# A change to a kernel

A Trainium2 kernel in raw Bass. Each change is traced through the code before it is run; then its result is given, and at the end why.

## The inputs

From the reference program:

~~~python
D_MODEL = 1024
BATCH = 1
SEQ = 256
DEPTH = 2
GRID_W = 64
CTX_LEN = 256
BLOCK = 128
EPS = 1e-6
ROPE_THETA = 10000.0
A_HEADS = 8
A_KV_HEADS = 2
A_HEAD_DIM = 128
A_Q = A_HEADS * A_HEAD_DIM
A_KV = A_KV_HEADS * A_HEAD_DIM
B_WIDTH = 512
B_CONV = 31
EVEN_IN = A_Q + 2 * A_KV + 2 * B_WIDTH
EVEN_OUT = A_Q + B_WIDTH
C_HEADS = 16
C_KV_HEADS = 2
C_HEAD_DIM = 64
C_WINDOW = 128
C_Q = C_HEADS * C_HEAD_DIM
C_KV = C_KV_HEADS * C_HEAD_DIM
D_INNER = 1024
D_HEAD_DIM = 64
D_HEADS = D_INNER // D_HEAD_DIM
D_STATE = 128
D_GROUPS = 2
D_CONV = 5
D_CHUNK = 128
D_XBC = D_INNER + 2 * D_GROUPS * D_STATE
ODD_CTX_LO = C_Q
ODD_CTX_HI = C_Q + 2 * C_KV + D_XBC + 2 * D_HEADS
ODD_IN = ODD_CTX_HI + D_INNER
ODD_OUT = C_Q + D_INNER
FFN_HIDDEN = -(-8 * D_MODEL // (3 * 256)) * 256
kernel_name = 'hybrid_prefix_diffusion_trunk'
~~~

The reference program's inputs, by name, type and shape:

~~~text
x: float32 [1, 256, 1024]
c: float32 [1, 1024]
ctx: float32 [1, 256, 1024]
c_ctx: float32 [1024]
mod_w: float32 [2, 1024, 6144]
mod_b: float32 [2, 6144]
norm1_g: float32 [2, 1024]
norm2_g: float32 [2, 1024]
ffn_w_in: float32 [2, 1024, 5632]
ffn_w_out: float32 [2, 2816, 1024]
ev_w_in: float32 [1, 1024, 2560]
ev_w_out: float32 [1, 1536, 1024]
ev_q_g: float32 [1, 128]
ev_k_g: float32 [1, 128]
ev_dw_w: float32 [1, 31, 512]
ev_dw_b: float32 [1, 512]
ev_cn_g: float32 [1, 512]
ev_cn_b: float32 [1, 512]
od_w_in: float32 [1, 1024, 3872]
od_w_out: float32 [1, 2048, 1024]
od_q_g: float32 [1, 64]
od_k_g: float32 [1, 64]
od_sink: float32 [1, 16]
od_conv_w: float32 [1, 5, 1536]
od_conv_b: float32 [1, 1536]
od_dt_bias: float32 [1, 2, 16]
od_A_log: float32 [1, 2, 16]
od_D: float32 [1, 16]
od_gnorm_g: float32 [1, 1024]
~~~

## The kernel

This version passes the check below. Parts that the changes do not touch are left out, as marked.

~~~python
import math
from contextlib import ExitStack
import numpy as np
import concourse.bass as bass
from concourse import mybir
F32 = mybir.dt.float32
F32R = mybir.dt.float32r
BF16 = mybir.dt.bfloat16
ALU = mybir.AluOpType
ACT = mybir.ActivationFunctionType
AX = mybir.AxisListType
P = 128
D = 1024
KD = D // P
LAT = 256
CTX = 256
T = LAT + CTX
TT = T // P
LT = LAT // P
DEPTH = 2
# ... lines 21 to 32 left out
BC = 256
RAW_SLOTS = 4
# ... lines 35 to 92 left out
DWB, CNG, CNB, CVB, GNG, CVEC, AQG, AKG, CQG, CKG, CVW = 128, 132, 136, 140, 152, 160, 176, 177, 178, 179, 180
DWW = 240
VEC_N = 364
SH1, SC1, G1, SH2, SC2, G2 = 0, 8, 16, 24, 32, 40
class Chain:
    def __init__(self, eng, sem):
        self.eng, self.sem, self.n = eng, sem, 0
    def mark(self, ins):
        ins.then_inc(self.sem, 1)
        self.n += 1
        return self.n
    def need(self, count):
        self.eng.wait_ge(self.sem, count)
# ... lines 106 to 109 left out
def build_trunk(nc, a, out):
    with ExitStack() as ctx:
# ... lines 112 to 130 left out
        Hhi = view("Hhi", [KD, T], r_h, F32R)
        Hlo = view("Hlo", [KD, T], r_h + KD * T * 4, F32R)
# ... lines 133 to 136 left out
        raw = view("raw", [RAW_SLOTS, 2048], r_raw)
        w_hi = view("w_hi", [2, 2048], r_split, F32R)
        w_lo = view("w_lo", [2, 2048], r_split + 16384, F32R)
        const = view("const", [CONST_N], r_const)
        modc = view("modc", [512], region(2048))
        vec = view("vec", [VEC_N], region(VEC_N * 4))
        cvec = view("cvec", [KD, 32], region(1024))
        mod = view("mod", [DEPTH, 48, 2], region(768))
        gain = view("gain", [4, KD, 2], region(256))
# ... lines 146 to 148 left out
        sm, smC = view("sm", [3, 8], r_sm), view("smC", [3, 8, 2], r_sm)
# ... lines 150 to 152 left out
        epsc = view("epsc", [1], region(32))
# ... lines 154 to 156 left out
        vrow = view("vrow", [3, P], r_big)
        x_rms = view("x_rms", [KD, T], r_h + KD * T * 4)
        n_h = view("n_h", [4, T], r_misc)
# ... lines 160 to 167 left out
        ptap = view("ptap", [T], r_big + 20480)
# ... lines 169 to 218 left out
        def cst(name, lo=0, hi=None, p0=0, p1=P):
            s, n = CONST_COLS[name]
            return const[p0:p1, s + lo:s + (n if hi is None else hi)]
        acc = psum("acc", [P, 4, 512])
        pmod = psum("pmod", [P, 512])
        p5 = psum("p5", [P, 512])
        p67 = psum("p67", [P, 2, 512])
        p6, p7 = p67[:, 0, :], p67[:, 1, :]
# ... lines 227 to 229 left out
        S = {}
        def s(name):
            if name not in S:
                S[name] = sem(name)
            return S[name]
        raw_loaded = [s(f"raw_loaded{i}") for i in range(RAW_SLOTS)]
        hi_split, lo_split, block_done = s("hi_split"), s("lo_split"), s("block_done")
# ... lines 237 to 255 left out
        for n, (_, src, col) in enumerate(blocksA):
# ... lines 257 to 284 left out
        for n, (kind, src, col) in enumerate(blocksC):
# ... lines 286 to 299 left out
        w_raw = [r for r, i in enumerate(stream) if i[0] == "w"]
# ... lines 301 to 303 left out
        def raw_block(r, kt, cols=BC):
            return raw[:, r % RAW_SLOTS, 0:kt * cols].rearrange("p (k n) -> p k n", k=kt)
        def split_block(w, kt, cols=BC):
            return [x[:, w % 2, 0:kt * cols].rearrange("p (k n) -> p k n", k=kt) for x in (w_hi, w_lo)]
        block = ctx.enter_context(nc.Block())
        fold = lambda x: x.rearrange("l (f p) -> (l f) p", p=P)
        VECTORS = [
            (1, CVEC - 128, 8, fold(a["c"])), (1, CVEC - 120, 8, a["c_ctx"].rearrange("(f p) -> f p", p=P)),
# ... lines 312 to 318 left out
        def small_rows(eng, part):
            for slot, r0, n, src in VECTORS[part::2]:
                eng.dma_start(vrow[r0:r0 + n, slot, :], src).then_inc(s("small_loaded"), 16)
            r0, name = ((CQG, "od_q_g"), (CKG, "od_k_g"))[part]
            for half in range(2):
                eng.dma_start(vrow[r0 - 128:r0 - 127, 1, half * C_HD:(half + 1) * C_HD], a[name])\
# ... lines 325 to 334 stand in the diff
                last = r - RAW_SLOTS
                if last in m_index:
                    sp.wait_ge(mod_used, m_index[last] + 1)
                else:
                    sp.wait_ge(lo_split, w_index[last] + 1)
            def load(r):
                item = stream[r]
                free(r)
                if item[0] == "mod":
                    _, l, j, k = item
                    sp.dma_start(raw[:, r % RAW_SLOTS, :],
                                 a["mod_w"][l, k * P:(k + 1) * P, j * MOD_COLS:(j + 1) * MOD_COLS])\
                        .then_inc(raw_loaded[r % RAW_SLOTS], 16)
                else:
                    _, src, k0, kt, col, cols = item
                    sp.dma_start(raw_block(r, kt, cols), src[:, k0:k0 + kt, col:col + cols])\
                        .then_inc(raw_loaded[r % RAW_SLOTS], 16)
            def load_loop(r, w, times, where):
                with sp.Fori(0, times) as it:
                    for q in range(4):
                        sp.wait_ge(lo_split, at(w + q - RAW_SLOTS + 1, it, 4))
                        src, kt = where(q, it)
                        sp.dma_start(raw_block(r + q, kt), src).then_inc(raw_loaded[(r + q) % RAW_SLOTS], 16)
            def load_ffn(l):
                r, w = FF[l]
                for half, nt in enumerate(HALF):
                    t0 = sum(HALF[:half])
                    alone = 1 - half
                    if alone:
# ... lines 364 to 369 left out
                        if l == 0:
                            sp.wait_ge(mod_used, 4 * KD)
                            sp.wait_ge(lo_split, w)
# ... lines 373 to 389 left out
            for r in range(FF[0][0]):
                if r == KD + 2:
                    first = sum(CONST_COLS["spread"])
                    sp.dma_start(const[:, first:], a["const"][:, first:]).then_inc(s("tables_loaded"), 16)
# ... lines 394 to 405 left out
            for half in range(2):
                for c in range(LT):
                    sp.wait_ge(*((s("out_first"), c + 1) if half == 0 else (s(f"out_ready{c}"), 1)))
                    cols = slice(512 * half, 512 * half + 512)
                    sp.dma_start(out[0, c * P:(c + 1) * P, cols], otile[:, c, cols]).then_inc(s("out_stored"), 16)
            sp.wait_ge(s("out_stored"), 16 * 2 * LT)
        def splitters(eng, kind):
            def split(w, it=None):
                r = w_raw[w]
                kt, cols = (8, BC) if it is not None else (stream[r][3], stream[r][5])
                n = kt * cols
                if kind == "hi":
                    eng.wait_ge(raw_loaded[r % RAW_SLOTS], at(16 * (r // RAW_SLOTS + 1), it, 16))
                    if w >= 2:
                        eng.wait_ge(block_done, at(w - 1, it, 4))
                    nc.scalar.activation(w_hi[:, w % 2, 0:n], raw[:, r % RAW_SLOTS, 0:n], ACT.Copy).then_inc(hi_split, 1)
                else:
                    eng.wait_ge(hi_split, at(w + 1, it, 4))
                    nc.vector.tensor_tensor(w_lo[:, w % 2, 0:n], raw[:, r % RAW_SLOTS, 0:n],
                                            w_hi[:, w % 2, 0:n].bitcast(F32), ALU.subtract).then_inc(lo_split, 1)
# ... lines 426 to 446 left out
        for kind, _, _ in blocksA:
# ... lines 448 to 463 left out
        for kind, _, _ in blocksC:
            who = {"x": "act", "dt": "act", "kv": "act", "q": "act", "z": "act"}[kind]
            reads[who] += 1
            C_READS.append((who, reads[who]))
        after_C_in = dict(reads)
        reads["dve"] += 4
        ffn_reads()
        @block.gpsimd
# ... lines 472 to 485 stand in the diff
            pool.wait_ge(s("pads_C"), 2)
            for i in range(8, XBC_T):
                pool.wait_ge(read_act, C_READS[x_block(i // 2)][1])
                o, src = conv_C(i)
                z = ptapC[:, 0:2, :] if i < 10 else ptapC[:, 0, :]
                step(nc.gpsimd.tensor_scalar(o, src(0), cvw(0, i), vec[:, CVB + i:CVB + i + 1], ALU.mult, ALU.add))
                for tap in range(1, S_CONV):
                    step(nc.gpsimd.tensor_scalar(z, src(tap), cvw(tap, i), 0.0, ALU.mult, ALU.add))
                    ins = nc.gpsimd.tensor_tensor(o, o, z, ALU.add)
# ... lines 495 to 498 left out
            pool.wait_ge(block_done, C_OUT)
            pool.wait_ge(s("da_ready"), 1)
            for k, (b, c, d) in enumerate(SEG):
# ... lines 502 to 513 left out
        @block.scalar
        def _(act):
            step = Chain(act, s("act_step"))
            split = splitters(act, "hi")
            A = nc.scalar.activation
# ... lines 519 to 528 stand in the diff
                elif n:
                    act.wait_ge(read_dve, updates + f // 2 + 1)
                if f >= 2:
                    act.wait_ge(s("ss_mm"), KD * n + f - 1)
                A(n_sq[:, f % 2, 0:t], X[:, f, 0:t], ACT.Square).then_inc(s("sq_ready"), 1)
            for f in range(1, KD, 2):
                act.wait_ge(s("xT_done"), f + 1)
                A(X[:, f, :], acc[:, f % 4, :], ACT.Copy).then_inc(s("xT_act"), 1)
                act.wait_ge(s("xT_dve"), f // 2 + 1)
# ... lines 538 to 543 stand in the diff
                A(n_rt[0:used, :], p5[0:used, 0:P], ACT.Sqrt, scale=1.0 / D, bias=epsc[0:used, 0:1])\
                    .then_inc(s("rt_ready"), 1)
            def norm(n, t, block):
                root(n, t)
                split(block)
                l, sh = n // 2, (SH1, SH2)[n % 2]
                for f in range(KD):
                    act.wait_ge(s("h_ready"), KD * n + f + 1)
                    for v in range(t // LAT):
                        cols = slice(v * LAT, (v + 1) * LAT)
# ... lines 554 to 566 stand in the diff
                if kind == "g":
                    A(sgate[:, n:n + 2, :], acc[:, lo:lo + 2, :], ACT.Sigmoid).then_inc(read_act, 1)
                if kind in ("k", "q"):
                    if nk >= 2:
                        act.wait_ge(s("aux_done"), nk - 1)
                    if nk == 0:
                        act.wait_ge(s("h_lo"), KD)
                    step(A(sqA[:, nk % 2, :, :], acc[:, lo:lo + 2, :], ACT.Square))
                    g0 = AKG if kind == "k" else AQG
                    A(QK[:, 2 * nk:2 * nk + 2, :], acc[:, lo:lo + 2, :], ACT.Copy,
                      scale=vec[:, g0:g0 + 1]).then_inc(read_act, 1)
                    nk += 1
                if nk == 2 and kind == "q":
                    act.wait_ge(s("aux_done"), 1)
                    for h in range(A_KV):
                        A(krt[:, h, :], (p5, p7)[h][:, :], ACT.Sqrt, scale=1.0 / A_HD, bias=epsc[:, 0:1])\
                            .then_inc(s("krt_ready"), 1)
            act.wait_ge(s("qrow_T"), 1)
            A(qsc[:, :, :], p5[:, 0:64].rearrange("p (t h) -> p t h", t=TT), ACT.Sqrt, scale=1.0 / A_HD,
              bias=epsc[:, 0:1]).then_inc(s("qsc_root"), 1)
            def attention(layer, units, O_hi, tile_units, pr, prT, nk_of, qcol, at_end, sink=None, between=None):
                n0 = layer * 32
                def out_hi(tile):
                    act.wait_ge(s("pv_done"), n0 + tile_units * (tile + 1))
                    w = tile_units * P if layer == 0 else LAT
                    A(O_hi[:, tile, 0:w], po[tile % 2][:, 0:w], ACT.Copy).then_inc(s("o_hi"), 1)
                def exp(u):
# ... lines 594 to 598 left out
                    A(pr[:, u % 3, c0 * P:T], sbank[u % 3][:, c0 * P:T], ACT.Exp, scale=qcol(u),
                      bias=sm[:, u % 3, 1:2], accum_out=sm[:, u % 3, 2:3]).then_inc(s("exp_done"), 1)
                    if sink is not None:
                        A(sm[:, u % 3, 3:4], sink(u), ACT.Exp, bias=sm[:, u % 3, 1:2]).then_inc(s("sink_done"), 1)
# ... lines 603 to 613 left out
            def copy_T(u, n, nk_of, prT):
# ... lines 615 to 618 left out
                A(prT[:, u % 2, 0:w], acc[:, 2 + u % 2, 0:w], ACT.Copy).then_inc(s("pT_copied"), 1)
# ... lines 620 to 625 left out
            def conv_activation():
                split(A_OUT + 1)
                act.wait_ge(s("var_mm"), BT)
                A(l_rt[:, :], pmod[:, :], ACT.Sqrt, scale=1.0 / B_WIDTH, bias=epsc[:, 0:1]).then_inc(s("lrt_ready"), 1)
                for n, i in enumerate(CONV_ORDER):
# ... lines 631 to 634 left out
                    step(A(yz[:, i % 2, :], yc[:, i, :], ACT.Silu, scale=vec[:, CNG + i:CNG + i + 1],
                           bias=vec[:, CNB + i:CNB + i + 1]))
                    A(hid_hi[:, 8 + i, :], yz[:, i % 2, :], ACT.Copy).then_inc(s("mixA_hi"), 1)
# ... lines 638 to 651 left out
            def ffn(l, t):
                w = FF[l][1]
                for half, nt in enumerate(HALF):
                    def gate(w, q, it, pair, per):
                        split(w + q + 2, it)
                        act.wait_ge(block_done, at(w + q + 1, it, 4))
                        act.wait_ge(read_dve, at(FFN_READS[l][2 * half]["dve"] + pair, it, per))
                        A(f_gate[:, :, 0:t], acc[:, 0:2, 0:t], ACT.Silu).then_inc(read_act, 1)
                    def up(w, q, it, pair, per, hcol):
                        split(w + q + 2, it)
                        act.wait_ge(read_dve, at(FFN_READS[l][2 * half]["dve"] + pair + 1, it, per))
                        A(hcol, f_h[:, :, 0:t], ACT.Copy).then_inc(s("hid_hi_done"), 1)
# ... lines 664 to 688 left out
            def silu_xc(tiles_):
                for i in tiles_:
                    act.wait_ge(s("conv_C_dve") if i < 8 else s("conv_C_pool"), i + 1 if i < 8 else i - 7)
                    o = XC[:, i, :] if i < 10 else Cc[:, i - 10, :]
                    A(o, o, ACT.Silu).then_inc(s("xc_ready"), 1)
            def xs_copy(k):
                act.wait_ge(s("xsT_done"), k + 1)
                A(xs_half(k), XS_BANK[k][:, :].rearrange("p (b n) -> p b n", b=2), ACT.Copy).then_inc(s("xs_act"), 1)
            for n, (kind, _, _) in enumerate(blocksC):
                if n:
                    split(w + n + 1)
                lo = 2 * (n % 2)
# ... lines 701 to 717 left out
                act.wait_ge(block_done, w + n + 1)
                if kind == "x":
# ... lines 720 to 730 left out
                    else:
                        A(XB[:, 10:12, 0, 2:2 + LAT], acc[:, lo:lo + 2, 0:LAT], ACT.Copy).then_inc(read_act, 1)
                elif kind == "dt":
                    A(dtT[0:32, :], acc[0:32, lo, :], ACT.Copy).then_inc(read_act, 1)
                elif kind == "kv":
                    step(A(sqK, acc[:, lo, :].rearrange("p (s t) -> p s t", s=2), ACT.Square))
                    step(A(Kc[:, :], acc[:, lo, :], ACT.Copy, scale=vec[:, CKG:CKG + 1]))
                    A(vT[:, :], acc[:, lo + 1, :], ACT.Copy).then_inc(read_act, 1)
                elif kind == "q":
# ... lines 740 to 744 left out
                    if nq == 0:
# ... lines 746 to 749 left out
                        A(Vc[:, :, :], pmod[:, :].rearrange("p (t n) -> p t n", t=TT), ACT.Copy).then_inc(s("v_ready"), 1)
# ... lines 751 to 756 left out
                elif kind == "z":
                    f = 2 * (n - 12)
                    A(Z[:, f:f + 2, :], acc[:, lo:lo + 2, 0:LAT], ACT.Silu).then_inc(read_act, 1)
            for k in range(4):
                act.wait_ge(s("xw_used"), (2, 2, 5, 5)[k])
                A(state[:, k // 2 * 2, k % 2, :], stbank[k // 2 * 4 + k % 2], ACT.Copy).then_inc(s("state_act"), 1)
# ... lines 763 to 779 left out
            A(qsc[:, 0:LT, :], qsc[:, 0:LT, :], ACT.Sqrt, scale=1.0 / C_HD, bias=epsc[:, 0:1]).then_inc(s("qsc_root"), 1)
            act.wait_ge(s("ssy_mm"), KD)
            A(yrs[:, :], pmod[:, 0:LAT], ACT.Sqrt, scale=1.0 / S_INNER, bias=epsc[:, 0:1]).then_inc(s("yrt_ready"), 1)
            def gated_hi(p):
                if 1 <= p <= 4:
                    for f in (2 * p - 2, 2 * p - 1):
                        act.wait_ge(s("yn_C"), f + 1)
                        A(mixC_hi[:, 8 + f, :], yN[:, f, :], ACT.Copy).then_inc(s("mixC_hi_done"), 1)
            def exp_pair(p):
# ... lines 789 to 792 left out
                for e in range(2):
                    h = 2 * tile + e
                    A(probC[:, p % 3, e, :], acc[:, 2 * (p % 2) + e, :], ACT.Exp, scale=qsc[:, t, h:h + 1],
                      bias=smC[:, p % 3, 1, e:e + 1], accum_out=smC[:, p % 3, 2, e:e + 1]).then_inc(s("expC_done"), 1)
                act.wait_ge(s("skC_ready"), p + 1)
                A(smC[:, p % 3, 3, :], smC[:, p % 3, 7, :], ACT.Exp).then_inc(s("sinkC_done"), 1)
            def out_hi_C(tile):
                act.wait_ge(s("pvC_done"), 2 * tile + 2)
                A(mixC_hi[:, tile, :], p5[:, 0:LAT], ACT.Copy).then_inc(s("o_hi"), 1)
            exp_pair(0)
            for p in range(PAIRS):
# ... lines 804 to 808 left out
                A(probTC[:, p % 2, :, :], p67[:, :, :], ACT.Copy).then_inc(s("pTC_copied"), 1)
# ... lines 810 to 812 left out
            split(C_OUT + 1)
# ... lines 814 to 818 left out
            A(otile[:, 1, 512:1024], OUT_BANK[1][1][:, :], ACT.Copy).then_inc(s("out_ready1"), 1)
        @block.vector
        def _(dve):
            step = Chain(dve, s("dve_step"))
            split = splitters(dve, "lo")
# ... lines 824 to 843 stand in the diff
                norm_of = {0: (2 * l, SC1, N1G), 2: (2 * l + 1, SC2, N2G)}.get(j)
                if norm_of:
                    k, sc, g0 = norm_of
                    for v in range(2):
                        step(V_.scalar_tensor_tensor(out=gain[:, k, :, v], in0=mod[:, l, sc:sc + KD, v], scalar=1.0,
                                                     in1=vec[:, g0 + KD * l:g0 + KD * (l + 1)], op0=ALU.add,
                                                     op1=ALU.mult))
                V_.memset(ysum[:, 0:1], 0.0).then_inc(s("mod_ready"), 1)
            def scaled(f, t, o):
                return V_.tensor_tensor(o, X[:, f, 0:t], p6[:, 0:t], ALU.mult)
            def inverse_root(n, t):
                used = 32 * (t // P)
# ... lines 856 to 869 stand in the diff
                def gained(f):
                    for v, cols in halves:
                        ins = V_.scalar_tensor_tensor(out=n_h[:, f % 4, cols], in0=X[:, f, cols],
                                                      scalar=gain[:, n, f, v:v + 1], in1=p6[:, cols], op0=ALU.mult,
                                                      op1=ALU.mult)
                    ins.then_inc(s("h_ready"), 1)
                def low(f):
                    dve.wait_ge(s("h_hi"), KD * n + f + 1)
                    for v, cols in halves:
                        ins = V_.scalar_tensor_tensor(out=Hlo[:, f, cols], in0=n_h[:, f % 4, cols],
                                                      scalar=mod[:, l, sh + f, v:v + 1], in1=Hhi[:, f, cols].bitcast(F32),
                                                      op0=ALU.add, op1=ALU.subtract)
                    ins.then_inc(s("h_lo"), 1)
                inverse_root(n, t)
                gained(0)
                for f in range(KD):
                    if f + 1 < KD:
                        gained(f + 1)
                    low(f)
                    if f == 3:
# ... lines 890 to 910 stand in the diff
                V_.tensor_tensor(out2, out2, tmp, ALU.add).then_inc(s("rope_done"), 1)
            def both(x):
                return x.unsqueeze(1).to_broadcast([P, 2, LAT])
            taps = [(tap, 2 * half + i) for half in range(BT // 2) for tap in range(B_CONV) for i in range(2)]
            tile_count, count = {}, [0]
            def conv_taps(n):
                for _ in range(min(n, len(taps))):
                    tap, i = taps.pop(0)
                    y = Y[:, i, :].rearrange("p (s t) -> p s t", s=2)
                    if tap == 0:
                        ins = V_.tensor_scalar(y, U[:, i, :, 0:LAT], vec[:, DWW + i:DWW + i + 1],
                                               vec[:, DWB + i:DWB + i + 1], ALU.mult, ALU.add)
                    else:
                        dve.wait_ge(s("conv_dve"), tile_count[i])
                        col = vec[:, DWW + tap * BT + i:DWW + tap * BT + i + 1]
                        ins = V_.scalar_tensor_tensor(out=y, in0=U[:, i, :, tap:tap + LAT], scalar=col, in1=y,
                                                      op0=ALU.mult, op1=ALU.add)
# ... lines 928 to 930 left out
            def conv_input(n):
                i0, lo = 2 * (n // 2), 2 * (n % 2)
                dve.wait_ge(block_done, n + 1)
# ... lines 934 to 948 left out
                V_.tensor_tensor(QK[:, h, :], QK[:, h, :], krt[:, h, :], ALU.mult).then_inc(s("k_scaled"), 1)
            dve.wait_ge(s("pads_A"), 1)
            for n in range(len(blocksA)):
                if n and blocksA[n - 1][0] == "a":
                    conv_input(n - 1)
# ... lines 954 to 960 stand in the diff
                    rope_tile(n - 6)
                if n in (7, 8):
                    scale_key(n - 7)
                conv_taps(TAPS[n][1])
            dve.wait_ge(s("aux_done"), 5)
            V_.tensor_copy(qrow[0:16, :], p7[0:16, :]).then_inc(s("qrow_ready"), 1)
            rope_tile(4)
            conv_taps(1)
            dve.wait_ge(block_done, len(blocksA))
# ... lines 970 to 975 left out
            def attention(layer, O_hi, O_lo, pr, nk_of, qcol, at_end, sink=None, between=None):
                n0 = 32 * layer
                def softmax_step(v, u):
# ... lines 979 to 1003 left out
                    if u is not None:
                        step.need(inverse)
                        p_ = pr[:, u % 3, nk_of(u)[0] * P:T]
                        V_.tensor_scalar(p_, p_, sm[:, u % 3, 4:5], None, ALU.mult).then_inc(s("p_norm"), 1)
                def out_lo(tile):
                    dve.wait_ge(s("o_hi"), 8 * layer + tile + 1)
                    w = T if layer == 0 else LAT
                    V_.tensor_tensor(O_lo[:, tile, 0:w], po[tile % 2][:, 0:w], O_hi[:, tile, 0:w].bitcast(F32),
                                     ALU.subtract).then_inc(s("o_lo"), 1)
# ... lines 1013 to 1029 left out
            def conv_centre(u):
                for i in {CONV_STATS + 1: (0, 1), CONV_STATS + 2: (2, 3)}.get(u, ()):
                    dve.wait_ge(s("mu_mm"), 1)
                    V_.scalar_tensor_tensor(out=yc[:, i, :], in0=pmod[:, :], scalar=-1.0 / B_WIDTH, in1=Y[:, i, :],
                                            op0=ALU.mult, op1=ALU.add).then_inc(s("yc_ready"), 1)
            def conv_norm():
# ... lines 1036 to 1040 left out
                for n, i in enumerate(CONV_ORDER):
                    dve.wait_ge(s("mixA_hi"), n + 1)
                    V_.tensor_tensor(hid_lo[:, 8 + i, :], yz[:, i % 2, :], hid_hi[:, 8 + i, :].bitcast(F32),
                                     ALU.subtract).then_inc(s("mixA_lo"), 1)
            attention(0, hid_hi, hid_lo, prob, lambda u: (0, 4) if u % 4 < 2 else (2, 2),
                      lambda u: qsc[:, u % 4, u // 4:u // 4 + 1], conv_norm, between=conv_centre)
            def update(l, g0, pair, m, t, it=None, norm=0):
                for i in range(2):
                    if i and norm:
                        ins.then_inc(s("x_first"), 1)
                        dve.wait_ge(block_done, LAST[norm - 1])
                    for v in range(t // LAT):
                        cols = slice(v * LAT, (v + 1) * LAT)
# ... lines 1054 to 1061 left out
            def out_projection(w, l, t, first=0):
                for n, (pair, _) in enumerate(OUT_ORDER[l]):
                    if n >= first:
                        split(w + n + 1)
                    if n in (2, 3, 5):
                        dve.wait_ge(block_done, w + n + 1)
# ... lines 1068 to 1075 left out
            def ffn(l, t):
                w = FF[l][1]
                hid = sum(HALF) // 2 * l
                for half, nt in enumerate(HALF):
                    R = FFN_READS[l][2 * half]
                    def up(w, q, it, pair, per, hi, lo):
                        split(w + q + 1, it)
                        dve.wait_ge(block_done, at(w + q + 1, it, 4))
# ... lines 1084 to 1088 left out
                        V_.tensor_tensor(lo, f_h[:, :, 0:t], hi.bitcast(F32), ALU.subtract).then_inc(s("hid_lo_done"), 1)
                        dve.wait_ge(s("hid_lo_done"), at(hid + pair + 1, it, per))
                    n_in = nt // 4
                    with dve.Fori(0, n_in) as it:
                        for p_ in range(2):
                            cols = bass.ds(it * 4 + 2 * p_, 2)
# ... lines 1095 to 1101 left out
                    if half == 0:
                        if l == 0:
                            mod_final(3)
                        with dve.Fori(0, 2) as it:
                            for q in range(4):
                                split(w + q + 2, it)
                                if q % 2:
                                    dve.wait_ge(block_done, at(w + q + 1, it, 4))
                                    update(l, G2, q // 2, 2 * (q // 2), t, it)
                    else:
                        for q in range(8):
# ... lines 1113 to 1117 left out
                            elif q % 2:
                                dve.wait_ge(block_done, w + q + 1)
# ... lines 1120 to 1170 left out
            for n, (kind, _, _) in enumerate(blocksC):
# ... lines 1172 to 1217 left out
                if n in (1, 3, 4, 5):
# ... lines 1219 to 1221 left out
                    for tap in range(S_CONV):
                        for i in (2 * j, 2 * j + 1):
                            o, src = conv_C(i)
# ... lines 1225 to 1309 left out
            def gated_norm(p):
# ... lines 1311 to 1318 left out
                if 2 <= p < 6:
                    for f in (2 * p - 4, 2 * p - 3):
                        dve.wait_ge(s("mixC_hi_done"), f + 1)
                        V_.tensor_tensor(mixC_lo[:, 8 + f, :], yN[:, f, :], mixC_hi[:, 8 + f, :].bitcast(F32),
                                         ALU.subtract).then_inc(s("mixC_lo_done"), 1)
            def softmax_pairs(v, u):
# ... lines 1325 to 1340 left out
                if v is not None:
# ... lines 1342 to 1345 left out
                    V_.scalar_tensor_tensor(out=sv[:, 7, :], in0=sv[:, 5, :], scalar=-1.0, in1=SINK[:, heads2],
                                            op0=ALU.mult, op1=ALU.add).then_inc(s("skC_ready"), 1)
# ... lines 1348 to 1367 left out
            split(C_OUT + 1)
# ... lines 1369 to 1373 left out
            V_.tensor_copy(otile[:, 0, 512:1024], OUT_BANK[1][0][:, :]).then_inc(s("out_ready0"), 1)
        @block.tensor
        def _(pe):
            mm = nc.tensor.matmul
            ident = cst("ident")
# ... lines 1379 to 1390 stand in the diff
                    ins = T_(acc[:, f % 4, t * P:(t + 1) * P], xin[:, t, f * P:(f + 1) * P])
                ins.then_inc(s("xT_done"), 1)
            def mod_unit(m):
                n, k = m // KD, m % KD
                r = m_raw[m]
                pe.wait_ge(raw_loaded[r % RAW_SLOTS], 16 * (r // RAW_SLOTS + 1))
                if m == 0:
                    pe.wait_ge(s("cvec_ready"), 1)
                if k == 0 and n:
                    pe.wait_ge(s("mod_ready"), n)
                if k == 0 and n == 3:
                    pe.wait_ge(s("lrt_ready"), 1)
                if k == 0 and n == 5:
                    pe.wait_ge(s("yrt_ready"), 1)
                for g in range(4):
                    ins = mm(pmod[32 * g:32 * g + 32, :], cvec[:, k, :], raw[:, r % RAW_SLOTS, g * 512:(g + 1) * 512],
# ... lines 1407 to 1415 stand in the diff
                for g in range(t // P):
                    ins = mm(p5[32 * g:32 * g + 32, 0:P], cst("ones", 0, 32), n_sq[:, f % 2, g * P:(g + 1) * P],
                             start=(f == 0), stop=(f == KD - 1))
                ins.then_inc(s("ss_mm"), 1)
            def spread_roots(n, t):
# ... lines 1421 to 1434 left out
            def product(outs, hi, lo, rhs, kts, first=True, last=True, ready=None, apart=False):
                order = [(m, j) for m in range(len(outs)) for j in range(kts)]
                if ready is not None:
                    order.sort(key=lambda mj: mj[1])
                for m, j in order:
                    if ready is not None and m == 0:
                        ready(j)
                    cols = slice(m * P, (m + 1) * P)
                    xh, xl = rhs(j)
                    mm(outs[m], hi[:, j, cols], xh, start=(first and j == 0), stop=False)
                    mm(outs[m], hi[:, j, cols], xl, start=False, stop=False)
                    ins = mm(outs[m], lo[:, j, cols], xh, start=False, stop=(last and j == kts - 1))
# ... lines 1447 to 1455 stand in the diff
                            for m, o in enumerate(outs):
                                cols = slice(m * width, (m + 1) * width)
                                mm(o, hi[:, j, cols], xh, start=(j == 0), stop=False)
                                mm(o, hi[:, j, cols], xl, start=False, stop=False)
                                ins = mm(o, lo[:, j, cols], xh, start=False, stop=(j == KD - 1))
                        if j0:
                            ins.then_inc(block_done, 1)
            def token_product(o, hi, lo, tt, cols):
                for j in range(KD):
                    xh, xl = (h[:, j, tt * P:(tt + 1) * P] for h in (Hhi, Hlo))
                    mm(o, xh, hi[:, j, cols], start=(j == 0), stop=False)
                    mm(o, xl, hi[:, j, cols], start=False, stop=False)
                    ins = mm(o, xh, lo[:, j, cols], start=False, stop=(j == KD - 1))
                return ins
            def stream_in(n):
                return lambda j: pe.wait_ge(s("h_lo"), KD * n + j + 1)
            H = lambda t: (lambda j: (Hhi[:, j, 0:t], Hlo[:, j, 0:t]))
            def auxA(m):
                n = 4 + m
                pe.wait_ge(read_act, A_READS[n][1])
                if m == 0:
                    mm(p5[:, :], cst("ones"), sqA[:, 0, 0, :], start=True, stop=True)
                    mm(p7[:, :], cst("ones"), sqA[:, 0, 1, :], start=True, stop=True)
                else:
                    if m == 1:
                        pe.wait_ge(s("krt_ready"), 2)
                    for i in range(2):
                        h = 2 * (m - 1) + i
                        mm(p7[0:16, :], cst("headA", 15 - h, 31 - h), sqA[:, m % 2, i, :], start=(h == 0),
# ... lines 1485 to 1488 left out
                    ins = mm(ROT_BANK[m % 2][:, i * LAT:(i + 1) * LAT], cst("rotA"), QK[:, 2 * m + i, 0:LAT], start=True, stop=True)
                ins.then_inc(s("aux_done"), 1)
            for n, (kind, _, _) in enumerate(blocksA):
                lo = 2 * (n % 2)
# ... lines 1493 to 1511 stand in the diff
                    pe.wait_ge(s("tables_loaded"), 16)
                    auxA(0)
                if 6 <= n <= 8:
                    auxA(n - 5)
            def query_roots():
                pe.wait_ge(s("qrow_ready"), 1)
                pe.wait_ge(s("rope_done"), 4)
                for t in range(TT):
                    ins = T_(p5[:, 16 * t:16 * t + 16], qrow[0:16, t * P:(t + 1) * P], 16)
# ... lines 1521 to 1524 left out
            def conv_sums(u):
                if u == CONV_STATS:
                    pe.wait_ge(s("conv_dve"), BT * B_CONV)
                    pe.wait_ge(s("mod_ready"), 3)
# ... lines 1529 to 1531 left out
                for i in {CONV_STATS + 3: (0, 1), CONV_STATS + 5: (2, 3)}.get(u, ()):
                    pe.wait_ge(s("yc_ready"), BT)
                    pe.wait_ge(s("yq_ready"), i + 1)
                    mm(pmod[:, :], cst("ones"), yq[:, i % 2, :], start=(i == 0), stop=(i == BT - 1)).then_inc(s("var_mm"), 1)
# ... lines 1536 to 1576 left out
            def scoresA(u):
                h, t = u // 4, u % 4
                cols = slice(0, T) if t < LT else slice(LAT, T)
# ... lines 1580 to 1592 left out
            def out_block(l, n):
                w, kt, hi, lo, t, reads0, waits, norm = OUT[l]
# ... lines 1595 to 1599 left out
                pe.wait_ge(lo_split, w + n + 1)
                w_h, w_l = split_block(w + n, kt)
                second = n in (2, 3, 5, 7)
                product([acc[:, 2 * (pair % 2) + m, 0:t] for m in range(2)], w_h, w_l,
                        lambda j: (hi[:, kt * part + j, 0:t], lo[:, kt * part + j, 0:t]), kt,
                        first=not second, last=second, apart=n == 7).then_inc(block_done, 1)
                square_sums(norm, n, t)
            OUT = ((A_OUT, 6, hid_hi, hid_lo, T, after_A_in["dve"],
# ... lines 1608 to 1619 left out
            def out_turn(half):
                for b in range(4):
# ... lines 1622 to 1624 left out
                    for c in range(LT):
                        T_(OUT_BANK[half][c][:, b * P:(b + 1) * P], X[:, f, c * P:(c + 1) * P])\
                            .then_inc(s(f"oT_done{half}"), 1)
            def ffn(l, t):
                w = FF[l][1]
                hid = sum(HALF) // 2 * l
                for half, nt in enumerate(HALF):
# ... lines 1632 to 1634 left out
                    def up_or_gate(w, q, it, pair, per):
                        side = q % 2
                        pe.wait_ge(read_dve if side else read_act, at(R["dve" if side else "act"] + pair, it, per))
                        pe.wait_ge(lo_split, at(w + q + 1, it, 4))
                        w_h, w_l = split_block(w + q, KD)
                        product([acc[:, 2 * side + m, 0:t] for m in range(2)], w_h, w_l, H(t), KD)\
                            .then_inc(block_done, 1)
                    alone = 1 - half
                    if alone:
                        pe.wait_ge(read_dve, R["dve"])
                        pe.wait_ge(lo_split, w + 1)
                        both_ready = stream_in(2 * l + 1)
                        def first_ready(j, w=w):
                            both_ready(j)
                            if j == KD // 2 - 1:
                                pe.wait_ge(lo_split, w + 2)
# ... lines 1651 to 1666 left out
                    def ffn_out(w, q, it, per, pair_use):
# ... lines 1668 to 1674 left out
                        w_h, w_l = split_block(w + q, kt)
# ... lines 1676 to 1724 left out
            for n, (kind, _, _) in enumerate(blocksC):
                lo = 2 * (n % 2)
# ... lines 1727 to 1738 left out
                elif kind == "dt":
                    pe.wait_ge(lo_split, w + n + 1)
                    w_h, w_l = split_block(w + n, KD, 32)
# ... lines 1742 to 1747 left out
                elif n > 1:
                    pe.wait_ge(lo_split, w + n + 1)
                    w_h, w_l = split_block(w + n, KD)
# ... lines 1751 to 1836 left out
            for k in range(16):
# ... lines 1838 to 1841 left out
                outs = [acc[64 * (h % 2):64 * (h % 2) + 64, b, h // 2 * LAT + c * P:h // 2 * LAT + (c + 1) * P]
# ... lines 1843 to 1954 left out
~~~

## The check

Each version is built for the chip and then run in the instruction-level simulator with its race detector on. The run must end, and the outputs must be finite and agree with the reference within bounds. A version can fail by a data race, a semaphore race, a deadlock, NaN or inf, wrong values, a read of memory that it has not written, or a refusal by the build. The simulator fills memory that was never written with NaN and refuses most reads of bytes that still belong to an earlier tile.

## Change 1, to the kernel above

~~~diff
--- before.py
+++ after.py
@@ -325,10 +325,10 @@
                     .then_inc(s("small_loaded"), 16)
         @block.sync
         def _(sp):
+            small_rows(sp, 0)
             for t in range(0, TT, LT):
                 src = (a["x"] if t < LT else a["ctx"])[0]
                 sp.dma_start(xin[:, t:t + LT, :], src.rearrange("(t p) d -> p t d", p=P)).then_inc(s("x_loaded"), 16)
-            small_rows(sp, 0)
             def free(r):
                 if r < RAW_SLOTS:
                     return
@@ -472,14 +472,6 @@
         def _(pool):
             step = Chain(pool, s("pool_step"))
             nc.gpsimd.memset(U[:, :, :, :], 0.0).then_inc(s("pads_A"), 1)
-            for f in range(KD):
-                if f % 2:
-                    pool.wait_ge(s("h_lo_dve"), f // 2 + 1)
-                    nc.gpsimd.memset(ptap[:, f:f + 1], 0.0).then_inc(s("h_lo"), 1)
-                    continue
-                pool.wait_ge(s("h_hi"), f + 1)
-                nc.gpsimd.tensor_tensor(Hlo[:, f, :], n_h[:, f % 4, :], Hhi[:, f, :].bitcast(F32), ALU.subtract)\
-                    .then_inc(s("h_lo"), 1)
             pool.wait_ge(s("h_lo"), 3 * KD)
             nc.gpsimd.memset(XB[:, :, :, 0:2], 0.0).then_inc(s("pads_C"), 1)
             nc.gpsimd.memset(XB[:, :, :, 2 + LAT:4 + LAT], 0.0).then_inc(s("pads_C"), 1)
@@ -519,10 +511,13 @@
             first = sum(CONST_COLS["spread"])
             act.dma_start(const[:, 0:first], a["const"][:, 0:first]).then_inc(s("const_loaded"), 16)
             small_rows(act, 1)
-            act.wait_ge(s("vec_ready"), 1)
             act.wait_ge(s("cvec_zero"), 1)
-            A(cvec[:, :, 0:2], vec[:, CVEC:CVEC + 16].rearrange("p (v k) -> p k v", v=2), ACT.Silu)\
-                .then_inc(s("cvec_ready"), 1)
+            A(sm[:, 0, 7:8], epsc[:, 0:1], ACT.Silu)
+            def condition():
+                act.wait_ge(s("vec_ready"), 1)
+                act.wait_ge(s("cvec_zero"), 2)
+                A(cvec[:, :, 0:2], vec[:, CVEC:CVEC + 16].rearrange("p (v k) -> p k v", v=2), ACT.Silu)\
+                    .then_inc(s("cvec_ready"), 1)
             def square(n, f, t, updates=0):
                 if n and f == KD - 2:
                     act.wait_ge(s("x_first"), n)
@@ -538,6 +533,8 @@
                 square(0, f - 1, T)
                 act.wait_ge(s("xT_act"), f // 2 + 1)
                 square(0, f, T)
+                if f == 3:
+                    condition()
             def root(n, t):
                 act.wait_ge(s("ss_mm"), KD * (n + 1))
                 used = 32 * (t // P)
@@ -554,13 +551,24 @@
                         ins = A(Hhi[:, f, cols], n_h[:, f % 4, cols], ACT.Identity, bias=mod[:, l, sh + f, v:v + 1])
                     ins.then_inc(s("h_hi"), 1)
             root(0, T)
-            split(0)
+            act.wait_ge(raw_loaded[w_raw[0] % RAW_SLOTS], 16 * (w_raw[0] // RAW_SLOTS + 1))
+            for half, done in enumerate((s("first_hi"), hi_split)):
+                cols = slice(1024 * half, 1024 * half + 1024)
+                A(w_hi[:, 0, cols], raw[:, w_raw[0] % RAW_SLOTS, cols], ACT.Copy).then_inc(done, 1)
+            act.wait_ge(s("mod_ready"), 1)
             for f in range(KD):
-                act.wait_ge(s("h_ready"), f + 1)
-                A(Hhi[:, f, :], n_h[:, f % 4, :], ACT.Copy).then_inc(s("h_hi"), 1)
+                act.wait_ge(s("x_rms_ready"), f + 1)
+                for v in range(2):
+                    cols = slice(v * LAT, (v + 1) * LAT)
+                    ins = A(Hhi[:, f, cols], x_rms[:, f, cols], ACT.Identity, scale=gain[:, 0, f, v:v + 1],
+                            bias=mod[:, 0, SH1 + f, v:v + 1])
+                ins.then_inc(s("h_hi"), 1)
+                if f == 3:
+                    split(1)
             nk = 0
             for n, (kind, _, _) in enumerate(blocksA):
-                split(n + 1)
+                if n:
+                    split(n + 1)
                 lo = 2 * (n % 2)
                 if kind in ("g", "k", "q"):
                     act.wait_ge(block_done, n + 1)
@@ -824,20 +832,28 @@
             V_ = nc.vector
             V_.memset(epsc[:, :], EPS).then_inc(s("cvec_zero"), 1)
             V_.memset(cvec[:, :, :], 0.0).then_inc(s("cvec_zero"), 1)
-            dve.wait_ge(s("vec_T"), 1)
-            V_.tensor_copy(vec[:, :], p7[:, 0:VEC_N]).then_inc(s("vec_ready"), 1)
             for f in range(0, KD, 2):
+                if f == 4:
+                    dve.wait_ge(s("vec_T"), 1)
+                    V_.tensor_copy(vec[:, :], p7[:, 0:VEC_N]).then_inc(s("vec_ready"), 1)
                 dve.wait_ge(s("xT_done"), f + 1)
                 V_.tensor_copy(X[:, f, :], acc[:, f % 4, :]).then_inc(s("xT_dve"), 1)
             GROUPS = [(l, j) for l in range(DEPTH) for j in range(3)]
             def mod_copy(n):
                 dve.wait_ge(mod_used, KD * (n + 1))
-                V_.tensor_copy(modc[:, :], pmod[:, :]).then_inc(s("modc_ready"), 1)
+                if n == 0:
+                    for b in range(4):
+                        ins = V_.tensor_copy(modc[:, b * P:(b + 1) * P], pmod[:, b * P:(b + 1) * P])
+                        if b < 3:
+                            ins.then_inc(s("modc_part"), 1)
+                else:
+                    ins = V_.tensor_copy(modc[:, :], pmod[:, :])
+                ins.then_inc(s("modc_ready"), 1)
             def mod_final(n):
                 l, j = GROUPS[n]
                 dve.wait_ge(s("modT_done"), n + 1)
                 for v in range(2):
-                    src = pmod[:, :].rearrange("p (b g c) -> p g b c", b=4, g=4)[:, :, :, v]
+                    src = (pmod if n else p7)[:, :].rearrange("p (b g c) -> p g b c", b=4, g=4)[:, :, :, v]
                     b0 = MODB + 48 * l + 16 * j
                     step(V_.tensor_tensor(mod[:, l, 16 * j:16 * j + 16, v].rearrange("p (g b) -> p g b", g=4), src,
                                           vec[:, b0:b0 + 16].rearrange("p (g b) -> p g b", g=4), ALU.add))
@@ -856,14 +872,6 @@
                 dve.wait_ge(s("rt_ready"), n + 1)
                 V_.reciprocal(n_rs[0:used, :], n_rt[0:used, :]).then_inc(s("rs_ready"), 1)
                 dve.wait_ge(s("rs_spread"), n + 1)
-            def modulated(n, f, t, src):
-                l, sh = n // 2, (SH1, SH2)[n % 2]
-                if f >= 4:
-                    dve.wait_ge(s("h_lo"), KD * n + f - 3)
-                for v in range(t // LAT):
-                    ins = V_.tensor_scalar(n_h[:, f % 4, v * LAT:(v + 1) * LAT], src[:, v * LAT:(v + 1) * LAT],
-                                           gain[:, n, f, v:v + 1], mod[:, l, sh + f, v:v + 1], ALU.mult, ALU.add)
-                ins.then_inc(s("h_ready"), 1)
             def norm(n, t, block):
                 l, sh = n // 2, (SH1, SH2)[n % 2]
                 halves = [(v, slice(v * LAT, (v + 1) * LAT)) for v in range(t // LAT)]
@@ -890,21 +898,38 @@
                         split(block)
             inverse_root(0, T)
             for f in range(KD):
-                ins = scaled(f, T, x_rms[:, f, :])
-            x_scaled = step.mark(ins)
+                scaled(f, T, x_rms[:, f, :]).then_inc(s("x_rms_ready"), 1)
             mod_copy(0)
             mod_final(0)
-            step.need(x_scaled)
-            modulated(0, 0, T, x_rms[:, 0, :])
-            modulated(0, 1, T, x_rms[:, 1, :])
-            split(0)
-            for f in range(2, KD + 2, 2):
-                if f < KD:
-                    modulated(0, f, T, x_rms[:, f, :])
-                    modulated(0, f + 1, T, x_rms[:, f + 1, :])
-                dve.wait_ge(s("h_hi"), f)
-                V_.tensor_tensor(Hlo[:, f - 1, :], n_h[:, (f - 1) % 4, :], Hhi[:, f - 1, :].bitcast(F32),
-                                 ALU.subtract).then_inc(s("h_lo_dve"), 1)
+            dve.wait_ge(s("mod_ready"), 1)
+            def first_modulated(f):
+                dve.wait_ge(s("x_rms_ready"), f + 1)
+                if f >= 4:
+                    dve.wait_ge(s("h_lo"), f - 3)
+                for v in range(2):
+                    cols = slice(v * LAT, (v + 1) * LAT)
+                    ins = V_.tensor_scalar(n_h[:, f % 4, cols], x_rms[:, f, cols], gain[:, 0, f, v:v + 1],
+                                           mod[:, 0, SH1 + f, v:v + 1], ALU.mult, ALU.add)
+                ins.then_inc(s("h_ready"), 1)
+            def first_split(half, ready, done):
+                cols = slice(1024 * half, 1024 * half + 1024)
+                dve.wait_ge(ready, 1)
+                V_.tensor_tensor(w_lo[:, 0, cols], raw[:, w_raw[0] % RAW_SLOTS, cols], w_hi[:, 0, cols].bitcast(F32),
+                                 ALU.subtract).then_inc(done, 1)
+            first_modulated(0)
+            for f in range(KD):
+                if f + 1 < KD:
+                    first_modulated(f + 1)
+                dve.wait_ge(s("h_ready"), f + 1)
+                dve.wait_ge(s("h_hi"), f + 1)
+                V_.tensor_tensor(Hlo[:, f, :], n_h[:, f % 4, :], Hhi[:, f, :].bitcast(F32), ALU.subtract)\
+                    .then_inc(s("h_lo"), 1)
+                if f == 0:
+                    first_split(0, s("first_hi"), s("first_lo"))
+                if f == 1:
+                    first_split(1, hi_split, lo_split)
+                if f == 4:
+                    split(1)
             def rope(out2, rot, tmp, cos, sin):
                 step(V_.tensor_tensor(tmp, rot, sin, ALU.mult))
                 step(V_.tensor_tensor(out2, out2, cos, ALU.mult))
@@ -954,7 +979,8 @@
                 conv_taps(TAPS[n][0])
                 if n == 9:
                     mod_copy(1)
-                split(n + 1)
+                if n:
+                    split(n + 1)
                 if n == 6:
                     dve.wait_ge(s("tables_loaded"), 16)
                 if n >= 6:
@@ -1379,12 +1405,13 @@
             def T_(o, x, n=P):
                 return nc.tensor.transpose(o, x, cst("ident", 0, n, 0, n))
             pe.wait_ge(s("const_loaded"), 16)
-            pe.wait_ge(s("small_loaded"), 16 * (len(VECTORS) + 4))
-            T_(p7[:, 0:128], vrow[:, 0, :])
-            T_(p7[:, 128:240], vrow[0:112, 1, :], 112)
-            T_(p7[:, 240:364], vrow[0:124, 2, :], 124).then_inc(s("vec_T"), 1)
             pe.wait_ge(s("x_loaded"), 32)
             for f in range(KD):
+                if f == 4:
+                    pe.wait_ge(s("small_loaded"), 16 * (len(VECTORS) + 4))
+                    T_(p7[:, 0:128], vrow[:, 0, :])
+                    T_(p7[:, 128:240], vrow[0:112, 1, :], 112)
+                    T_(p7[:, 240:364], vrow[0:124, 2, :], 124).then_inc(s("vec_T"), 1)
                 if f >= 4:
                     pe.wait_ge(s("xT_act") if f % 2 else s("xT_dve"), (f - 4) // 2 + 1)
                 for t in range(TT):
@@ -1407,9 +1434,12 @@
                              start=(k == 0), stop=(k == KD - 1))
                 ins.then_inc(mod_used, 1)
             def mod_T(n):
-                pe.wait_ge(s("modc_ready"), n + 1)
+                if n:
+                    pe.wait_ge(s("modc_ready"), n + 1)
                 for b in range(4):
-                    ins = T_(pmod[:, b * P:(b + 1) * P], modc[:, b * P:(b + 1) * P])
+                    if n == 0:
+                        pe.wait_ge(*((s("modc_part"), b + 1) if b < 3 else (s("modc_ready"), 1)))
+                    ins = T_((pmod if n else p7)[:, b * P:(b + 1) * P], modc[:, b * P:(b + 1) * P])
                 ins.then_inc(s("modT_done"), 1)
             def sum_square(n, f, t):
                 pe.wait_ge(s("sq_ready"), KD * n + f + 1)
@@ -1447,9 +1477,11 @@
                     if apart and m == 0 and j == kts - 1:
                         ins.then_inc(s("first_done"), 1)
                 return ins
-            def paired_product(blocks, rhs, ready):
+            def paired_product(blocks, rhs, ready, enter=None):
                 for j0 in (0, KD // 2):
-                    for outs, hi, lo, width in blocks:
+                    for b, (outs, hi, lo, width) in enumerate(blocks):
+                        if enter is not None:
+                            enter(b, j0)
                         for j in range(j0, j0 + KD // 2):
                             ready(j)
                             xh, xl = rhs(j)
@@ -1493,19 +1525,26 @@
                 if n >= 2:
                     who, count = A_READS[n - 2]
                     pe.wait_ge(read_act if who == "act" else read_dve, count)
-                pe.wait_ge(lo_split, n + 1)
+                if n > 1:
+                    pe.wait_ge(lo_split, n + 1)
                 w_h, w_l = split_block(n, KD)
-                if kind == "v":
+                if n == 0:
+                    def first_weights(b, j0):
+                        if j0 == 0:
+                            pe.wait_ge(*((s("first_lo"), 1) if b == 0 else (lo_split, 2)))
+                    paired_product([([acc[:, 2 * b + m, :] for m in range(2)], *split_block(b, KD), P) for b in range(2)],
+                                   H(T), stream_in(0), first_weights)
+                elif kind == "v":
                     for t in range(TT):
                         ins = token_product(acc[:, lo + t // 2, (t % 2) * BC:(t % 2 + 1) * BC], w_h, w_l, t, slice(0, BC))
                         if t == 1:
                             auxA(4)
                         if t == 2:
                             mod_T(1)
-                else:
-                    ins = product([acc[:, lo + m, :] for m in range(2)], w_h, w_l, H(T), KD,
-                                  ready=stream_in(0) if n == 0 else None)
-                ins.then_inc(block_done, 1)
+                elif n > 1:
+                    ins = product([acc[:, lo + m, :] for m in range(2)], w_h, w_l, H(T), KD)
+                if n > 1:
+                    ins.then_inc(block_done, 1)
                 if 1 <= n <= 8:
                     mod_unit(KD + n - 1)
                 if n == 5:
~~~

### Trace

1. Hunks in order.
- SP: `small_rows(sp, 0)` moves before the two x loads; `vrow`, `xin`, `small_loaded`, `x_loaded`.
- Pool: the first-norm loop goes, with its `h_lo_dve` and `h_hi` waits and a `ptap` memset.
- ACT start: a dummy Silu from `epsc` into `sm[:, 0, 7:8]`; `condition()` moves to after f == 3.
- ACT first norm: `w_hi` slot 0 in halves (`first_hi`, `hi_split`), `Hhi` straight from `x_rms`, `split(1)` early, no split at n = 0.
- DVE start: the `vec` copy moves to f == 4; `mod_copy(0)` is in quarters (`modc_part`); `mod_final(0)` reads `p7`.
- DVE first norm: `modulated` goes; `x_rms_ready`, `first_modulated` and `first_split` come.
- PE: the `vec_T` transposes move to f == 4; `mod_T(0)` writes `p7`; blocks 0 and 1 go through `paired_product` over acc banks 0 to 3.

2. Does the start deadlock? PE f = 0..3 has no bank wait. At f = 4 it waits for `small_loaded`, which only SP and ACT DMAs raise and which nothing holds back. Then f = 4..7 wait for `xT_dve` 1, `xT_act` 1, `xT_dve` 2, `xT_act` 2. DVE gives `xT_dve` 1 and 2 at f = 0 and 2, before its `vec_T` wait. ACT gives `xT_act` 2 at its f = 3 copy, before `square(0, 2)` waits for `ss_mm` 1. So the PE loop ends.

3. `condition()` now follows `square(0, 3)`, which waits for `ss_mm` 2. `mod_unit(0)` waits for `cvec_ready`. If PE issued `mod_unit(0)` before the second `sum_square`, a cycle would form. The PE calls lie in left-out lines 1421 to 1434, so their order cannot be read. The printed lines show no cycle, and this stays a residual doubt.

4. Conditioning data. ACT waits for `cvec_zero` 1 before reading `epsc`; the first DVE memset raises it. `condition` waits for `cvec_zero` 2 and `vec_ready` 1, so the `cvec` memset has finished before columns 0:2 are overwritten. The dummy Silu has legal SBUF operands [P,1], and `sm` is read only much later, after further ACT semaphores. `vrow` is now read after early squares and X copies have begun. Its base is `r_big`; the address of `n_sq` is left out, so no overlap can be claimed.

5. `p7` reuse. Its chain is `vec_T`, the DVE copy, `vec_ready`, ACT `cvec_ready`, PE `mod_unit(0)`, then `mod_T(0)`. The copy is therefore complete before PE rewrites the bank. During `mod_T(0)` DVE reads `pmod`, another bank, so there is no collision as the PSUM page of the Trainium skill defines one (two engines, same bank and quadrant). Quarter b is transposed after `modc_part` b+1 for b = 0, 1, 2 and `modc_ready` 1 for b = 3; only DVE raises these. `mod_final(0)` waits for `modT_done` 1 and takes `p7`. The next printed writer of `p7` is `auxA(0)`, behind `mod_unit(8)`, which waits for `mod_ready` 1. That same wait protects `pmod`.

6. `x_rms` and `Hlo` share bytes at `r_h + KD * T * 4`. Could writing `Hlo[:, f]` destroy an unread `x_rms[:, f]`? The readers are ACT's two Identity halves and DVE's `first_modulated(f)`. Before the write DVE waits for `h_ready` f+1 and `h_hi` f+1, covering both. At f = 0, tile 1 is modulated first and only tile 0 is overwritten. At f = 3, `first_modulated(4)` waits for `h_lo` 1, so `n_h` slot 0 has been used by `Hlo` 0. At f = 7 nothing more is modulated. The last tile closes as well.

7. Values. ACT forms scale·x + bias with `gain` and `mod` per half; DVE forms the same in `n_h` and subtracts the F32R `Hhi`. Their sum returns `n_h`, so an ACT rounding difference goes into `Hlo`. Both engines wait for `mod_ready` 1 before using the parameters. The pointer scalars are [P,1] SBUF views, legal on both.

8. Split counts. A half is 1024 elements, four k-tiles of 256. ACT: `first_hi` 1, `hi_split` 1, then `split(1)` makes `hi_split` 2; loop n = 1 does `split(2)`. DVE: half 0 after `first_hi`, half 1 after `hi_split` 1 giving `lo_split` 1, then `split(1)` at f == 4 giving 2, and n = 1 does `split(2)`. The sequence has no gap or duplicate. SP reuses block 0's raw slot on `lo_split` 1, raised after both halves on the in-order DVE; the ACT reads precede through `hi_split`.

9. `paired_product` by hand. j0 = 0, b = 0: wait `first_lo` 1, k-tiles 0..3, `h_lo` 1..4. b = 1: wait `lo_split` 2. j0 = 4, b = 0: `h_lo` 5..8 and no new wait for the weights, but `lo_split` 2 already covers half 1 of block 0. Each block increments `block_done` once in the second half, 2 in total, and n = 1 adds none. The accumulations stay open side by side in distinct banks, so no `first_mm` clears another group's bits. Earlier X readers of banks 2 and 3 finished before `ss_mm`, hence before `h_lo`.

10. Can the pair block itself? `lo_split` 2 needs DVE f = 4, which needs `h_hi` 5 and `h_lo` 1; neither needs PE. ACT's `split(1)` needs only a raw load, and `split(1)` skips the `block_done` wait. Loads of the four slots after the mod units are freed by `mod_used` up to 8. Then `split(2)` waits for `block_done` 1, raised by block 0's last matmul, so `w_hi` slot 0 is free. `w_lo` slot 0 follows by `hi_split` 3. ACT's Sigmoid at n = 0 reads banks 0 and 1 after `block_done` 1 while PE writes 2 and 3.

11. Removed Pool work. `h_lo` still totals 8 for norm 0, now all from DVE, and Pool's remaining wait for `3 * KD` stays reachable. No printed line uses `h_lo_dve`. The `x_scaled` mark goes along with its `need`; later needs use returned counts. Four semaphore names come and one goes; the total cannot be formed.

12. Weighing. The riskiest new access is `Hlo` over `x_rms` with two readers, closed by `dve.wait_ge(s("h_hi"), f + 1)` and the `h_ready` wait. What remains is the unseen PE order around `mod_unit(0)`, and an unseen alias of `vrow`. The forecast is a pass.

Verdict before the run: it passes the check (chance of passing: 77 in 100).

### Result

The version passed the check. It also gave the right result on a Trainium2 chip.

## Why change 1 passed

A near version failed with a data race:

~~~text
PsumBankConflict: PSUM bank conflict (core 0): PE WRITE(pmod) and the earlier DVE READ(pmod) both use PSUM bank 4, partitions 0-31, and nothing orders them: the earlier instruction is DVE instruction #20 and engine PE is only synchronized with DVE instructions through #17.
Prior Instruction I-2213 : DVE TensorCopy out=[dt.float32@modc_60_set+384:[[512, 128], [1, 128]]] in=[dt.float32@pmod_set+384:[[512, 128], [1, 128]]]  update:S[modc_ready]++1
[cut]
~~~

From that version to this one:

~~~diff
--- before.py
+++ after.py
@@ -854,5 +854,5 @@
                 dve.wait_ge(s("modT_done"), n + 1)
                 for v in range(2):
-                    src = pmod[:, :].rearrange("p (b g c) -> p g b c", b=4, g=4)[:, :, :, v]
+                    src = (pmod if n else p7)[:, :].rearrange("p (b g c) -> p g b c", b=4, g=4)[:, :, :, v]
                     b0 = MODB + 48 * l + 16 * j
                     step(V_.tensor_tensor(mod[:, l, 16 * j:16 * j + 16, v].rearrange("p (g b) -> p g b", g=4), src,
@@ -1440,5 +1440,5 @@
                     if n == 0:
                         pe.wait_ge(*((s("modc_part"), b + 1) if b < 3 else (s("modc_ready"), 1)))
-                    ins = T_(pmod[:, b * P:(b + 1) * P], modc[:, b * P:(b + 1) * P])
+                    ins = T_((pmod if n else p7)[:, b * P:(b + 1) * P], modc[:, b * P:(b + 1) * P])
                 ins.then_inc(s("modT_done"), 1)
             def sum_square(n, f, t):
~~~

The weak place is the quartered copy in `mod_copy(0)`. PE starts `mod_T(0)` at `modc_part` 1, when only the first quarter has left `pmod`; DVE may still be reading the other three. PSUM conflicts go by bank and quadrant, not by column (the PSUM page and the message agree), so no transpose may then write `pmod`. The line that keeps this right is `ins = T_((pmod if n else p7)[:, b * P:(b + 1) * P], ...)`, matched by `src = (pmod if n else p7)` in `mod_final`.

The near version wrote those transposes to `pmod`. Its message names the DVE copy at `pmod_set+384`, the fourth quarter, which raises `modc_ready`. That read is DVE #20, and PE is ordered only through #17. The four copies fit #17 to #20, so the PE write is likely the b = 0 transpose, admitted by `modc_part` 1.

In this version `p7` is free in time: the copy of `vec` out of it raises `vec_ready`. ACT needs that for `cvec_ready`, and `mod_unit(0)` waits for it before `mod_T(0)`. Later use of `pmod` waits for `mod_ready` 1 in `mod_unit(8)`. For n > 0 the copy is whole and `modc_ready` n+1 covers it.

The trace in hindsight. The forecast was right. Step 5 decided it: transposes in `p7` while DVE reads `pmod`, with the chain through `vec_ready` and `cvec_ready`. Step 10 is false in "which needs `h_hi` 5 and `h_lo` 1": in the f = 4 trip `first_modulated(5)` waits for `h_lo` 2. DVE itself raised that at f = 1, so the conclusion stands. Step 3 rested on the left-out place of the `mod_unit(0)` call, and step 4 left open whether `vrow` overlaps a buffer written early. Step 10's slot reuse also leans on a stream order that is not printed. The simulator run settles that no deadlock and no race over `vrow` occurs there; the chip run adds only a right result.

To carry over. When a PSUM evacuation is cut into parts so that PE can start after the first, check that PE's new output lies in another bank than the one still being read, and that this bank's last reader is ordered before PE.
